# A change to a kernel

A Trainium2 kernel in Tile for eight cores. Each change is traced through the code before it is run; then its result is given, and at the end why.

## The inputs

From the reference program:

~~~python
D_MODEL = 1024
BATCH = 1
SEQ = 1024
DEPTH = 1
D_MIX = D_MODEL
ATTN_HEADS = 8
ATTN_HEAD_DIM = 64
ATTN_WIDTH = ATTN_HEADS * ATTN_HEAD_DIM
MLSTM_HEADS = 4
MLSTM_HEAD_DIM = 128
MLSTM_WIDTH = MLSTM_HEADS * MLSTM_HEAD_DIM
DILATED_PATTERNS = ((128, 1), (512, 4), (2048, 16))
ATTN_BLOCK = 128
ROPE_THETA = 500000.0
ROPE_DIM = ATTN_HEAD_DIM // 4
CONV_WIDTH = 4
MLSTM_CHUNK = 64
D_FF = 4 * D_MODEL
PLE_DIM = 256
RMS_EPS = 1e-6
IN_PROJ_WIDTH = 3 * ATTN_WIDTH + 4 * MLSTM_WIDTH + 2 * MLSTM_HEADS
kernel_name = "hymba_dilated_attn_mlstm_block"
_first_inputs = setup_float32
~~~

## The kernel

This version passes the check below. Parts that the changes do not touch are left out, as marked.

~~~python
import math
from contextlib import ExitStack
import numpy as np
import ml_dtypes
from concourse import bass, mybir
from concourse.kernels.custom_comms.operand import get_peer_info
from concourse.libnrt import PhysicalAddress, logical_to_physical_core_id
F32 = mybir.dt.float32
BF = mybir.dt.bfloat16
AF = mybir.ActivationFunctionType
OP = mybir.AluOpType
GROUPS = [list(range(8))]
ALL = ("core_a", "core_b", "hbm")
EPS = 1e-6
BIG = 30000.0
def input_shard_spec():
    return {
        "x": (None, ALL, None),
        "p": (None, None, ALL, None),
        "mlstm_norm_g": (None, ALL),
        "w_up": (None, None, "hbm"),
        "w_down": (None, "hbm", None),
    }
def _tables():
# ... lines 25 to 31 left out
    C = np.ones((128, 1024))
    S = np.zeros((128, 1024))
# ... lines 34 to 69 left out
def kernel(tc, ins, outs):
# ... lines 71 to 73 left out
    pid = nc.partition_id()
    def bc(ap, n):
        return ap.unsqueeze(len(ap.shape)).to_broadcast(list(ap.shape) + [n])
    def after(a, b):
        tc.add_manual_dep(a.ins, b.ins.name, mybir.DependencyInfo(mybir.DependencyClass.Sync, mybir.DependencyReason.DATA),
                          reason="queue depth")
    with (
        tc.sbuf_pool(name="p0", bufs=1, side="left") as p0,
        tc.sbuf_pool(name="wu", bufs=1, side="right") as wu,
        tc.psum_pool(name="pb", bufs=2) as pbig,
        tc.psum_pool(name="pm", bufs=4) as pmed,
        ExitStack() as stack,
    ):
        cur = []
        def T(shape, dt, name, tag=None):
            pool = p0 if name in P0 else cur[0]
            return pool.tile(shape, dt, name=name, tag=tag or name)
        pa_cm = tc.sbuf_pool(name="pa", bufs=1, side="left")
        cur.append(pa_cm.__enter__())
        wk_cm = tc.sbuf_pool(name="wk", bufs=2, side="left")
        wk = wk_cm.__enter__()
        bulk = []
        def load(dst, src, first=None):
            d = nc.sync.dma_start(out=dst, in_=src)
            if first is not None:
                after(d, first)
            if len(bulk) >= 3:
                after(d, bulk[-3])
            bulk.append(d)
        def pair_send(cc, sem, dst, src):
            for arm in tc.SwitchCoreId([mybir.EngineType.Pool], n=128):
                peer = PhysicalAddress.from_phys(logical_to_physical_core_id(arm.logical ^ 1))
                mask = get_peer_info(arm.pa, peer).peer_dma_mask
                cc.remote_dma(dst, src, remote_sem=sem, pid=peer.pnc, routing_id=peer.rid, dma_engine_mask=mask)
                cc.wait_inc(sem, bin(mask).count("1"), acquire=[dst])
        x_sb = T([128, 1024], BF, "x_sb")
        nc.sync.dma_start(out=x_sb[:], in_=ins["x"][0])
        gv = T([8, 128], BF, "gv")
        nc.sync.dma_start(out=gv[:], in_=ins["norm_mix_g"][0].rearrange("(k p) -> k p", p=128))
        tab = {}
        def table(n):
            h = tabs[n]
            tab[n] = T(list(h.shape), h.dtype, "t_" + n)
            return nc.sync.dma_start(out=tab[n][:], in_=h[:, :])
        table("early")
        w_in = ins["w_in"][0].rearrange("(k p) n -> p k n", p=128)
        wg = T([128, 8, 8], BF, "wg")
        nc.sync.dma_start(out=wg[:], in_=w_in[:, :, 3584:3592])
        wq = T([128, 8, 128], BF, "wq")
        wa = T([128, 8, 128], BF, "wa")
        wn = T([128, 8, 192], BF, "wn")
        o0 = 1536
        c64 = pid * 64
        c2 = pid // 2
        for dst, o in ((wq, o0), (wa, 0)):
            for a in range(2):
                nc.gpsimd.dma_start(out=dst[:, :, 64 * a : 64 * a + 64], in_=w_in[:, :, bass.ds(c64 + o + 512 * a, 64)])
        cw = T([4, 128], BF, "cw")
        cbr = T([1, 128], BF, "cbr")
        for a in range(2):
            nc.sync.dma_start(out=cw[:, 64 * a : 64 * a + 64], in_=ins["conv_w"][0][:, bass.ds(c64 + 512 * a, 64)])
            nc.sync.dma_start(out=cbr[:, 64 * a : 64 * a + 64], in_=ins["conv_b"][:, bass.ds(c64 + 512 * a, 64)])
        gb = T([128, 2], BF, "gb")
        nc.sync.dma_start(out=gb[:, 0:1], in_=ins["gate_b"][0, bass.ds(c2, 1)].partition_broadcast(128))
        nc.sync.dma_start(out=gb[:, 1:2], in_=ins["gate_b"][0, bass.ds(c2 + 4, 1)].partition_broadcast(128))
        ident = tab["early"][:, 0:128]
        ones = T([128, 128], F32, "ones")
        nc.vector.memset(ones[:], 1.0)
# ... lines 142 to 145 left out
        def rstd(dst, ss, n, k, name, m=1.0):
            ms = p0.tile([128, 4], F32, name=name)
            nc.vector.tensor_scalar(out=ms[:, 0:k], in0=ss, scalar1=m / n, scalar2=m * EPS, op0=OP.mult, op1=OP.add)
            nc.gpsimd.tensor_tensor(out=dst, in0=ms[:, 0:k], in1=mhalf[:, 0:k], op=OP.pow)
        man = {mybir.EngineType.PE, mybir.EngineType.Activation, mybir.EngineType.DVE}
        manual = tc.manual_schedule(engines=man)
        manual.__enter__()
        wz = T([128, 128], BF, "wz")
        nc.vector.memset(wz[:], 0.0)
        wps = pbig.tile([128, 1024], F32, name="b")
        def warm(n):
            for _ in range(n):
                nc.tensor.matmul(wps[:, 0:128], wz[:], wz[:], start=True, stop=True)
        warm(20)
        sqj = T([128, 1024], BF, "sqj")
        ss0 = T([128, 1], F32, "ss0")
        nc.scalar.activation(out=sqj[:], in_=x_sb[:], func=AF.Square, accum_out=ss0[:])
        gps = pmed.tile([128, 24], BF, name="m")
        nc.tensor.transpose(gps[:, 0:8], gv[:], ident[0:8, 0:8])
        gT = T([128, 8], F32, "gT")
        nc.vector.tensor_copy(out=gT[:], in_=gps[:, 0:8])
        ups = pmed.tile([128, 8, 128], BF, name="m")
        for k in range(8):
            nc.tensor.transpose(ups[:, k, :], x_sb[:, 128 * k : 128 * k + 128], ident)
        uo = T([128, 2, 4, 128], BF, "uo")
        nc.vector.tensor_tensor(out=uo[:, 0], in0=ups[:, 0:4, :], in1=bc(gT[:, 0:4], 128), op=OP.mult)
        for k in range(4):
            nc.scalar.mul(uo[:, 1, k, :], ups[:, 4 + k, :], gT[:, 4 + k : 5 + k])
# ... lines 174 to 177 left out
        wgf = T([128, 8, 8], F32, "wgf")
        nc.vector.tensor_tensor(out=wgf[:], in0=wg[:], in1=bc(gT[:], 8), op=OP.mult)
        wgh = T([128, 8, 2, 8], BF, "wgh")
        nc.vector.tensor_copy(out=wgh[:, :, 0, :], in_=wgf[:])
        nc.vector.tensor_tensor(out=wgh[:, :, 1, :], in0=wgf[:], in1=wgh[:, :, 0, :], op=OP.subtract)
        gap = pmed.tile([128, 16], F32, name="m")
        for k in range(8):
            nc.tensor.matmul(gap[:, 0:16], xT[:, k, :], wgh[:, k], start=(k == 0), stop=(k == 7))
        g16 = T([128, 16], F32, "g16")
        nc.vector.tensor_scalar_mul(g16[:], gap[:, 0:16], val[:, 0:1])
        nc.vector.tensor_tensor(out=val[:, 1:9], in0=g16[:, 0:8], in1=g16[:, 8:16], op=OP.add)
        hl = T([128, 2, 9], BF, "hl")
        nc.vector.tensor_copy(out=hl[:, 0, :], in_=val[:])
        nc.vector.tensor_tensor(out=hl[:, 1, :], in0=val[:], in1=hl[:, 0, :], op=OP.subtract)
        gx = T([128, 8, 3, 2], BF, "gx")
        nc.vector.tensor_copy(out=gx[:, :, 0, :], in_=hl[:, :, 0].unsqueeze(1).to_broadcast([128, 8, 2]))
        gx5 = gx[:].rearrange("p (h a) t l -> p h a t l", a=2)
        for a in range(2):
            for l in range(2):
                nc.vector.tensor_copy(out=gx5[:, :, a, 1:3, l], in_=hl[:, l, 1:9].rearrange("p (t h) -> p h t", t=2))
        warm(36)
        cps = pmed.tile([128, 8], BF, name="m")
        nc.tensor.transpose(cps[:, 0:4], cw[:], ident[0:4, 0:4])
        cwT = T([128, 4], F32, "cwT")
# ... lines 202 to 208 left out
        grx = T([128, 8, 6], BF, "grx")
        with tc.collective(replica_groups=GROUPS, alternate_barrier_sems=True, shared_outs=[uT[:], grx[:]], sems=3) as cc:
            incs, trig = [], []
            for h in range(2):
                incs.append(cc.remote_dma_broadcast_einops(uT[:, h], uo[:, h], remote_sem=cc.sems[h], repeat="R p k t -> S p R k t"))
            incs.append(cc.remote_dma_broadcast_einops(grx[:], gx[:].rearrange("p s t l -> p s (t l)"), remote_sem=cc.sems[2],
                                                       rearrange="R p S f -> S p R f"))
            got = []
            for h in range(2):
                got.append(cc.wait_inc(cc.sems[h], incs[h], acquire=[uT[:, h]]))
            got.append(cc.wait_inc(cc.sems[2], incs[2], acquire=[grx[:]]))
        after(table("f32s"), got[0])
        after(table("sel"), got[0])
# ... lines 222 to 231 left out
        w_out = wu.tile([128, 8, 1024], BF, name="w_out", tag="wog")
        for q in range(4):
            load(w_out[:, 2 * q : 2 * q + 2, :], ins["w_out"][0].rearrange("(k p) n -> p k n", p=128)[:, 2 * q : 2 * q + 2, :])
        gb3 = {}
        for n, src in (("g2b", "norm_mlp_g"), ("g3b", "norm_ple_g"), ("fg", None)):
            gb3[n] = T([128, 1024], BF, n)
            load(gb3[n][:], (ins[src][0] if src else ins["final_norm_g"][:]).partition_broadcast(128))
        w_up = []
        for q in range(4):
            w_up.append(wu.tile([128, 8, 512], BF, name=f"w_up{q}"))
            for h in range(2):
                load(w_up[q][:, 4 * h : 4 * h + 4, :],
                     ins["w_up"][0].rearrange("(k p) n -> p k n", p=128)[:, 4 * h : 4 * h + 4, 512 * q : 512 * q + 512])
        identf, tri = tab["f32s"][:, 0:128], tab["f32s"][:, 128:256]
        tps = [pbig.tile([128, 1024], F32, name="b") for _ in range(2)]
        def projT(w, ps, g):
            for h in range(2):
                for k in range(4):
                    nc.tensor.matmul(ps[:, 512 * h : 512 * h + 512], w[:, 4 * g + k, :], uT[:, g, 4 * h : 4 * h + 4, k, :],
                                     start=(g == 0 and k == 0), stop=(g == 1 and k == 3))
        projT(wq, tps[0], 0)
        projT(wa, tps[1], 0)
        v3 = T([128, 8, 3], F32, "v3")
        grx4 = grx[:].rearrange("p c (t l) -> p c t l", l=2)
        nc.vector.tensor_tensor(out=v3[:], in0=grx4[:, :, :, 0], in1=grx4[:, :, :, 1], op=OP.add)
        rt = v3[:, :, 0]
        rbc = T([128, 1024], F32, "rbc")
        for h in range(2):
            ps = pmed.tile([128, 512], F32, name="m")
            for i in range(4):
                c = 4 * h + i
                for l in range(2):
                    nc.tensor.matmul(ps[:, 128 * i : 128 * i + 128], grx[:, c, l : l + 1].to_broadcast([128, 128]), ident,
                                     start=(l == 0), stop=(l == 1))
            nc.scalar.copy(rbc[:, 512 * h : 512 * h + 512], ps[:])
        fi = T([128, 2, 8], F32, "fi")
        for a in (1, 0):
            nc.vector.tensor_scalar_add(fi[:, a, :], v3[:, :, 1 + a], gbf[:, a : a + 1])
        rh = T([128, 8], F32, "rh")
        nc.vector.tensor_scalar_mul(rh[:], rt, 0.5)
        ab = T([128, 8], F32, "ab")
        nc.scalar.activation(out=ab[:], in_=fi[:, 1, :], func=AF.Abs)
        nc.scalar.activation(out=ab[:], in_=ab[:], func=AF.Exp, scale=-1.0)
        nc.scalar.activation(out=ab[:], in_=ab[:], func=AF.Ln, bias=1.0)
        projT(wq, tps[0], 1)
        projT(wa, tps[1], 1)
        xq = T([128, 1028], BF, "xq")
        nc.vector.memset(xq[:, 0:4], 0.0)
        qkr = T([128, 1024], BF, "qkr")
        for h in range(2):
            sl = slice(512 * h, 512 * h + 512)
            nc.vector.tensor_tensor(out=xq[:, 4 + 512 * h : 516 + 512 * h], in0=tps[0][:, sl], in1=rbc[:, sl], op=OP.mult)
        lf = T([128, 8], F32, "lf")
        nc.vector.scalar_tensor_tensor(out=lf[:], in0=fi[:, 1, :], scalar=0.0, in1=ab[:], op0=OP.min, op1=OP.subtract)
        zero8 = T([128, 8], F32, "zero8")
        nc.gpsimd.memset(zero8[:], 0.0)
        th = T([128, 1024], F32, "th")
        qkT = T([128, 2, 1024], BF, "qkT")
        def conv(h):
            zc = pmed.tile([128, 512], F32, name="m")
            nc.tensor.matmul(zc[:], cbr[:], onesb[:], start=True, stop=False)
            for j in range(4):
                nc.tensor.matmul(zc[:], dg[:, j, :], xq[:, 512 * h + j + 1 : 512 * h + j + 513], start=False, stop=(j == 3))
            nc.scalar.activation(out=th[:, 512 * h : 512 * h + 512], in_=zc[:], func=AF.Tanh, scale=0.5)
            return zc
        def silu(h, zc):
            hs = slice(512 * h, 512 * h + 512)
            for a in range(2):
                sl = slice(64 * a, 64 * a + 64)
                nc.vector.scalar_tensor_tensor(out=qkT[0:64, a, hs], in0=th[sl, hs], scalar=1.0, in1=zc[sl, :],
                                               op0=OP.add, op1=OP.mult)
        V = T([128, 8, 129], BF, "V")
        nc.gpsimd.memset(V[:, :, 128:129], 1.0)
        og = T([128, 8, 64], F32, "og")
        def nat(b, dve):
            ps = pmed.tile([128, 2, 256], F32, name="m")
            for i in range(2):
                c = 2 * b + i
                for k in range(8):
                    nc.tensor.matmul(ps[:, i, 0:192], uT[:, k // 4, c, k % 4, :], wn[:, k, :], start=(k == 0), stop=(k == 7))
            for i in range(2):
                c = 2 * b + i
                nc.scalar.activation(out=og[:, c, :], in_=ps[:, i, 128:192], func=AF.Tanh, scale=rh[:, c : c + 1])
                if not dve:
                    nc.scalar.mul(V[:, c, 0:128], ps[:, i, 0:128], v3[:, c, 0:1])
            if dve:
                nc.vector.tensor_tensor(out=V[:, 2 * b : 2 * b + 2, 0:128], in0=ps[:, :, 0:128],
                                        in1=bc(v3[:, 2 * b : 2 * b + 2, 0], 128), op=OP.mult)
        zc0 = conv(0)
        zc1 = conv(1)
        bps = pmed.tile([128, 2, 8], F32, name="m")
        nc.tensor.matmul(bps[:, 0, :], tri, lf[:], start=True, stop=True)
        nc.tensor.matmul(bps[:, 1, :], ones[:], lf[:], start=True, stop=True)
        for h in range(2):
            sl = slice(512 * h, 512 * h + 512)
            nc.vector.tensor_tensor(out=qkr[:, sl], in0=tps[1][:, sl], in1=rbc[:, sl], op=OP.mult)
        silu(0, zc0)
        Bc = T([128, 2, 8], F32, "Bc")
        nc.vector.tensor_copy(out=Bc[:], in_=bps[:])
        inc8 = T([128, 8], F32, "inc8")
        nc.vector.tensor_tensor_scan(out=inc8[:], data0=Bc[:, 1, :], data1=zero8[:], initial=0.0, op0=OP.add, op1=OP.add)
        B = T([128, 8], F32, "B")
        nc.vector.tensor_tensor(out=B[:], in0=inc8[:], in1=Bc[:, 1, :], op=OP.subtract)
        nc.vector.tensor_tensor(out=B[:], in0=B[:], in1=Bc[:, 0, :], op=OP.add)
        a_ = T([128, 8], F32, "a_")
        nc.vector.tensor_tensor(out=a_[:], in0=fi[:, 0, :], in1=B[:], op=OP.subtract)
        silu(1, zc1)
        with tc.collective(replica_groups=GROUPS, alternate_barrier_sems=True, shared_outs=[qkT[64:128]], sems=1) as cc:
            pair_send(cc, cc.sems[0], qkT[64:128], qkT[0:64])
        rps = pbig.tile([128, 1024], F32, name="b")
        for h in range(2):
            nc.tensor.matmul(rps[:, 512 * h : 512 * h + 512], tab["early"][:, 128:256], qkr[:, 512 * h : 512 * h + 512], start=True, stop=True)
        aps = pmed.tile([128, 128], F32, name="m")
        nc.tensor.transpose(aps[0:8, :], a_[:], identf)
        aT = T([8, 128], F32, "aT")
        nc.vector.tensor_copy(out=aT[:], in_=aps[0:8, :])
        cm = T([8, 128], F32, "cm")
        nc.vector.tensor_tensor_scan(out=cm[:], data0=aT[:], data1=aT[:], initial=-3.0e38, op0=OP.max, op1=OP.max)
        d8 = T([8, 8], F32, "d8")
        nc.vector.tensor_scalar_mul(d8[:], identf[0:8, 0:8], cm[:, 127:128])
        nat(0, False)
        mps = pmed.tile([128, 2, 8], F32, name="m")
        nc.tensor.transpose(mps[:, 0, :], cm[:], identf[0:8, 0:8])
        nc.tensor.matmul(mps[:, 1, :], ones[0:8, :], d8[:], start=True, stop=True)
        rs = T([128, 1024], BF, "rs")
        qk = T([64, 2, 1024], BF, "qk")
        nc.gpsimd.tensor_tensor(out=qkr[:], in0=qkr[:], in1=tab["rope"][:, 128:1152], op=OP.mult)
        for h in range(2):
            hs = slice(512 * h, 512 * h + 512)
            nc.vector.tensor_tensor(out=rs[:, hs], in0=rps[:, hs], in1=tab["rope"][:, 1152 + 512 * h : 1664 + 512 * h], op=OP.mult)
        mm = T([128, 2, 8], F32, "mm")
        nc.vector.tensor_copy(out=mm[:], in_=mps[:])
        A9 = T([128, 9], F32, "A9")
        nc.gpsimd.memset(A9[:, 0:1], 0.0)
        nc.vector.tensor_tensor_scan(out=A9[:, 1:9], data0=mm[:, 1, :], data1=mm[:, 1, :], initial=0.0, op0=OP.max, op1=OP.max)
        apv = T([8, 8], F32, "apv")
        ap1 = T([8, 1], F32, "ap1")
        nc.vector.tensor_tensor(out=apv[:], in0=A9[0:8, 0:8], in1=identf[0:8, 0:8], op=OP.mult)
        nc.vector.reduce_sum(out=ap1[:], in_=apv[:], axis=mybir.AxisListType.X)
        Mr = T([8, 128], F32, "Mr")
        nc.vector.tensor_scalar_max(Mr[:], cm[:], ap1[:])
        Mh = T([8, 2, 128], BF, "Mh")
        nc.vector.tensor_copy(out=Mh[:, 0, :], in_=Mr[:])
        nc.vector.tensor_tensor(out=Mh[:, 1, :], in0=Mr[:], in1=Mh[:, 0, :], op=OP.subtract)
        for h in range(2):
            hs = slice(512 * h, 512 * h + 512)
            for a in range(2):
                sl = slice(64 * a, 64 * a + 64)
                nc.vector.tensor_tensor(out=qk[:, a, hs], in0=qkr[sl, hs], in1=rs[sl, hs], op=OP.add)
        M = T([128, 8], F32, "M")
        nc.vector.tensor_tensor(out=M[:], in0=mm[:, 0, :], in1=A9[:, 0:8], op=OP.max)
        ex = T([128, 4, 8], F32, "ex")
        nc.vector.tensor_tensor(out=ex[:, 0, :], in0=A9[:, 0:8], in1=M[:], op=OP.subtract)
        nc.vector.tensor_tensor(out=ex[:, 1, :], in0=a_[:], in1=A9[:, 1:9], op=OP.subtract)
        nc.vector.tensor_tensor(out=ex[:, 2, :], in0=A9[:, 0:8], in1=A9[:, 1:9], op=OP.subtract)
        lnf = math.log(4.0 * math.sqrt(128.0))
        nc.vector.scalar_tensor_tensor(out=ex[:, 3, :], in0=M[:], scalar=-1.0, in1=B[:], op0=OP.mult, op1=OP.subtract)
        nc.vector.tensor_scalar_add(ex[:, 3, :], ex[:, 3, :], lnf)
        nat(1, False)
        nc.scalar.activation(out=ex[:], in_=ex[:], func=AF.Exp)
        dec = T([128, 65, 7], F32, "dec")
        nc.gpsimd.memset(ex[:, 2, 0:1], 0.0)
        nc.gpsimd.tensor_copy(out=dec[:], in_=ex[:, 2, 0:7].unsqueeze(1).to_broadcast([128, 65, 7]))
        W = T([128, 8, 128], BF, "W")
        sel = tab["sel"][:].rearrange("c (a p) -> c a p", p=128)
        def wmask(b):
            ps = pmed.tile([128, 4, 128], F32, name="m")
            nc.tensor.matmul(ps[:], ident, tab["rope"][:, 0:128].unsqueeze(1).to_broadcast([128, 4, 128]), start=True, stop=False,
                             skip_group_check=True)
            for i in range(4):
                for l in range(2):
                    nc.tensor.matmul(ps[:, i, :], sel[:, 4 * b + i, :], Mh[:, l, :], start=False, stop=(l == 1), skip_group_check=True)
            for i in range(4):
                c = 4 * b + i
                nc.scalar.activation(out=W[:, c, :], in_=ps[:, i, :], func=AF.Exp, scale=-1.0, bias=a_[:, c : c + 1])
        snd_a = T([128, 8, 64], BF, "snd_a")
        snd_m = T([128, 8, 66], BF, "snd_m")
        st = {}
        def scores(c):
            n = 128 * (c + 1)
            ps = pbig.tile([128, 1024], F32, name="b")
            for a in range(0, n, 512):
                e = min(n, a + 512)
                nc.tensor.matmul(ps[:, a:e], qk[:, 0, 128 * c : 128 * c + 128], qk[:, 1, a:e], start=True, stop=True)
            sm = wk.tile([128, 1024], F32, name="sm")
            nm = wk.tile([128, 1], F32, name="nm")
            nc.vector.tensor_tensor_reduce(out=sm[:, 0:n], in0=ps[:, 0:n], in1=tab["lmask"][:, 1024 - n :], scale=-1.0,
                                           scalar=3.0e38, op0=OP.add, op1=OP.min, accum_out=nm[:])
            P = wk.tile([128, 1024], BF, name="P")
            den = wk.tile([128, 1], F32, name="den")
            nc.scalar.activation(out=P[:, 0:n], in_=sm[:, 0:n], func=AF.Exp, scale=-1.0, bias=nm[:], accum_out=den[:])
            st[c] = [P, den, None]
        def flip(c):
            pt = pmed.tile([128, 8, 128], BF, name="m")
            for a in range(c + 1):
                nc.tensor.transpose(pt[:, a, :], st[c][0][:, 128 * a : 128 * a + 128], ident)
            PT = wk.tile([128, 8, 128], BF, name="PT")
            nc.scalar.copy(PT[:, 0 : c + 1, :], pt[:, 0 : c + 1, :])
            st[c][2] = PT
        def mix(c):
            P, den, PT = st[c]
            rd = wk.tile([128, 1], F32, name="rd")
            nc.vector.reciprocal(out=rd[:], in_=den[:])
            ov = pmed.tile([128, 64], F32, name="m")
            for a in range(c + 1):
                nc.tensor.matmul(ov[:, 0:64], PT[:, a, :], V[:, a, 0:64], start=(a == 0), stop=(a == c))
            nc.vector.tensor_scalar_mul(snd_a[:, c, :], ov[:, 0:64], rd[:])
        qT, kT = qkT[:, 0, :], qkT[:, 1, :]
        kn = T([128, 8, 128], BF, "kn")
        vs = T([128, 8, 65], BF, "vs")
        PS = T([128, 8, 128], BF, "PS")
        Cb = T([128, 65, 7], BF, "Cb")
        num = T([128, 8, 65], F32, "num")
        D = T([128, 8], F32, "D")
# ... lines 446 to 448 left out
        def m_kn():
            kps = pmed.tile([128, 8, 128], BF, name="m")
            for c in range(8):
                nc.tensor.transpose(kps[:, c, :], kT[:, 128 * c : 128 * c + 128], ident)
            nc.scalar.copy(kn[:], kps[:])
        def m_ps(b):
            ps = pmed.tile([128, 4, 128], F32, name="m")
            for i in range(4):
                c = 4 * b + i
                nc.tensor.matmul(ps[:, i, :], kT[:, 128 * c : 128 * c + 128], qT[:, 128 * c : 128 * c + 128], start=True, stop=True)
            nc.vector.tensor_tensor(out=PS[:, 4 * b : 4 * b + 4, :], in0=ps[:], in1=W[:, 4 * b : 4 * b + 4, :], op=OP.mult)
        def m_state():
            ps = pmed.tile([128, 65, 7], F32, name="m")
            for c in range(7):
                nc.tensor.matmul(ps[:, :, c], kn[:, c, :], vs[:, c, :], start=True, stop=True)
            nc.vector.tensor_tensor_scan(out=Cb[:].rearrange("p e c -> p (e c)"), data0=dec[:].rearrange("p e c -> p (e c)"),
                                         data1=ps[:].rearrange("p e c -> p (e c)"), initial=0.0, op0=OP.mult, op1=OP.add)
        def m_pj(b):
            pj = pmed.tile([128, 4, 128], F32, name="m")
            for i in range(4):
                c = 4 * b + i
                nc.tensor.matmul(pj[:, i, 0:65], PS[:, c, :], V[:, c, 64:129], start=True, stop=True)
            nc.scalar.copy(num[:, 4 * b : 4 * b + 4, :], pj[:, :, 0:65])
        def m_out(b):
            pi = pmed.tile([128, 4, 128], F32, name="m")
            lo = 1 if b == 0 else 0
            for i in range(lo, 4):
                c = 4 * b + i
                nc.tensor.matmul(pi[:, i, 0:65], qT[:, 128 * c : 128 * c + 128], Cb[:, :, c - 1], start=True, stop=True)
            cs = slice(4 * b + lo, 4 * b + 4)
            nc.vector.tensor_tensor(out=h2q65[:, lo:4, :], in0=pi[:, lo:4, 0:65], in1=bc(ex[:, 0, cs], 65), op=OP.mult)
            nc.vector.tensor_tensor(out=num[:, cs, :], in0=num[:, cs, :], in1=h2q65[:, lo:4, :], op=OP.add)
            cs = slice(4 * b, 4 * b + 4)
            nc.vector.tensor_tensor(out=D[:, cs], in0=num[:, cs, 64], in1=ex[:, 3, cs], op=OP.max)
            nc.vector.scalar_tensor_tensor(out=D[:, cs], in0=num[:, cs, 64], scalar=-1.0, in1=D[:, cs], op0=OP.mult, op1=OP.max)
            nc.vector.reciprocal(out=D[:, cs], in_=D[:, cs])
            nc.vector.tensor_tensor(out=hh[:, cs, :], in0=num[:, cs, 0:64], in1=bc(D[:, cs], 64), op=OP.mult)
            nc.scalar.activation(out=h2q[:, cs, :], in_=hh[:, cs, :], func=AF.Square)
            nc.vector.tensor_tensor(out=snd_m[:, cs, 0:64], in0=hh[:, cs, :], in1=og[:, cs, :], op=OP.mult)
        def m_ss(b):
            cs = slice(4 * b, 4 * b + 4)
            nc.vector.reduce_sum(out=ssm[:, cs], in_=h2q[:, cs, :], axis=mybir.AxisListType.X)
            nc.vector.tensor_copy(out=snd_m[:, cs, 64], in_=ssm[:, cs])
            nc.vector.tensor_tensor(out=snd_m[:, cs, 65], in0=ssm[:, cs], in1=snd_m[:, cs, 64], op=OP.subtract)
        h2q65 = T([128, 4, 65], F32, "h2q65")
        scores(7)
        wmask(0)
        scores(6)
        nat(2, True)
        wmask(1)
        nat(3, True)
        nc.gpsimd.tensor_scalar(out=og[:], in0=og[:], scalar1=1.0, scalar2=0.5, op0=OP.add, op1=OP.mult)
        nc.gpsimd.tensor_tensor(out=og[:], in0=og[:], in1=mg[:].unsqueeze(1).to_broadcast([128, 8, 64]), op=OP.mult)
        flip(7)
        m_kn()
        nc.vector.tensor_tensor(out=vs[:], in0=V[:, :, 64:129], in1=bc(ex[:, 1, :], 65), op=OP.mult)
        flip(6)
        scores(5)
        mix(7)
        m_ps(0)
        mix(6)
        m_ps(1)
        flip(5)
        scores(4)
        m_state()
        m_pj(0)
        mix(5)
        flip(4)
        scores(3)
        m_pj(1)
        m_out(0)
        mix(4)
        flip(3)
        scores(2)
        m_out(1)
        mix(3)
        flip(2)
        scores(1)
        m_ss(0)
        m_ss(1)
        mix(2)
        flip(1)
        scores(0)
        mix(1)
        flip(0)
        mix(0)
        reca = T([128, 8, 64], BF, "reca")
        recm = T([128, 8, 66], BF, "recm")
        with tc.collective(replica_groups=GROUPS, alternate_barrier_sems=True, shared_outs=[reca[:], recm[:]], sems=2) as cc:
            for sem, dst, src in ((cc.sems[0], reca, snd_a), (cc.sems[1], recm, snd_m)):
                inc = cc.remote_dma_broadcast_einops(dst[:], src[:], remote_sem=sem, rearrange="R p S f -> S p R f")
                cc.wait_inc(sem, inc, acquire=[dst[:]])
        pps = pmed.tile([128, 2, 128], BF, name="m")
        for k in range(2):
# ... lines 543 to 546 left out
        for h in range(2):
            plp = pmed.tile([128, 512], F32, name="m")
# ... lines 549 to 553 left out
        pa_cm.__exit__(None, None, None)
        pb = stack.enter_context(tc.sbuf_pool(name="pbb", bufs=1, side="left", reuse_waits="tile"))
        cur[0] = pb
        w_dn = []
        for q in range(4):
            w_dn.append(pb.tile([128, 4, 1024], BF, name=f"w_dn{q}"))
# ... lines 560 to 572 left out
        for g, src in ((0, reca), (1, rm)):
            ps = pmed.tile([128, 4, 128], BF, name="m")
# ... lines 575 to 577 left out
        hp = [pbig.tile([128, 1024], F32, name="b") for _ in range(2)]
        hb = T([128, 1024], BF, "hb")
        h1 = T([128, 1024], F32, "h1")
        u2 = pb.tile([128, 2, 8, 128], BF, name="u2")
# ... lines 582 to 586 left out
        w_gt = wu.tile([128, 8, 1024], BF, name="w_gt", tag="wog")
# ... lines 588 to 590 left out
        for h in range(2):
# ... lines 592 to 594 left out
            ps = pmed.tile([128, 4, 128], BF, name="m")
# ... lines 596 to 598 left out
        with tc.collective(replica_groups=GROUPS, alternate_barrier_sems=True, shared_outs=[u2[:, 1]], sems=1) as cc:
# ... lines 600 to 604 left out
        nc.vector.reciprocal(out=r2[:], in_=r2[:])
        aT = pb.tile([128, 2, 16, 128], BF, name="aTm")
        for s in range(2):
            for b in range(4):
                ps = pmed.tile([128, 4, 128], F32, name="m")
# ... lines 610 to 612 left out
                rl = pb.tile([128, 4, 128], F32, name="rl", bufs=2)
                nc.scalar.activation(out=rl[:], in_=ps[:], func=AF.Relu)
                nc.vector.tensor_tensor(out=aT[:, s, 4 * b : 4 * b + 4, :], in0=rl[:], in1=rl[:], op=OP.mult)
        def down(s, yp, sl):
            for f in range(16):
                nc.tensor.matmul(yp[:, 0:512], aT[:, s, f, :], w_dn[f // 4][:, f % 4, sl], start=(f == 0), stop=(f == 15))
        ysn = pb.tile([128, 1024], F32, name="ysn")
        yrc = pb.tile([128, 1024], F32, name="yrc")
        for h in range(2):
            y1 = pbig.tile([128, 1024], F32, name="b")
# ... lines 623 to 625 left out
        with tc.collective(replica_groups=GROUPS, alternate_barrier_sems=True, shared_outs=[yrc[:]], sems=1) as cc:
            pair_send(cc, cc.sems[0], yrc[:], ysn[:])
        nc.vector.scalar_tensor_tensor(out=h1[:], in0=yrc[:], scalar=r2[:], in1=h1[:], op0=OP.mult, op1=OP.add)
        hb2 = pb.tile([128, 1024], BF, name="hb2")
        h2 = pb.tile([128, 1024], F32, name="h2")
        ss2 = T([128, 2], F32, "ss2")
        u3 = pb.tile([128, 8, 128], BF, name="u3")
        for h in range(2):
            sl = slice(512 * h, 512 * h + 512)
            yp = pbig.tile([128, 1024], F32, name="b")
# ... lines 636 to 639 left out
            ps = pmed.tile([128, 4, 128], BF, name="m")
# ... lines 641 to 647 left out
        gp = [pmed.tile([128, 512], F32, name="m") for _ in range(2)]
        tg = pb.tile([128, 1024], F32, name="tg")
# ... lines 650 to 665 left out
        ob = pb.tile([128, 2, 512], BF, name="ob")
# ... lines 667 to 669 left out
        oa = pb.tile([128, 2, 8, 512], BF, name="oa")
        with tc.collective(replica_groups=GROUPS, alternate_barrier_sems=True, shared_outs=[oa[:]], sems=2) as cc:
            incs = [cc.remote_dma_broadcast_einops(oa[:, h], ob[:, h], remote_sem=cc.sems[h], repeat="R p f -> S p R f") for h in range(2)]
            for h in range(2):
                cc.wait_inc(cc.sems[h], incs[h], acquire=[oa[:, h]])
        for h in range(2):
            nc.sync.dma_start(out=out[0].rearrange("(r p) f -> p r f", p=128)[:, :, 512 * h : 512 * h + 512], in_=oa[:, h])
~~~

## The check

Each version is built for the chip and then run in the instruction-level simulator with its race detector on. The run must end, and the outputs must be finite and agree with the reference within bounds. A version can fail by a data race, a semaphore race, a deadlock, NaN or inf, wrong values, a read of memory that it has not written, or a refusal by the build. The simulator fills memory that was never written with NaN and refuses most reads of bytes that still belong to an earlier tile. Tile gives a tile its slot at its first write; tiles of one tag take their slots in the order in which the code first writes them, while other ready work may be reordered; a deadlock over slots is found when the kernel is built. The race detector takes semaphore waits and drains, with what follows from them, as order. Queue order serves between TensorE's matmuls and transposes, except in the row-tile case below; on another engine it does not order a compute instruction's write after an earlier compute instruction's read, whatever the distance. It also counts as data races, when nothing orders them, two engines on one PSUM bank and 32-partition quadrant, reads included; two matmuls from different row tiles of one tiling mode into one bank and quadrant; and two Pool instructions in which different Q7 cores both read or both write the same 16 partitions, the cores being counted from each operand's start partition. A wait on an engine's compute instruction covers its earlier compute instructions. Most reads of SBUF or PSUM bytes last written under another tensor's name are refused, padding included.

## Change 1, to the kernel above

~~~diff
--- before.py
+++ after.py
@@ -90,7 +90,7 @@
             return pool.tile(shape, dt, name=name, tag=tag or name)
         pa_cm = tc.sbuf_pool(name="pa", bufs=1, side="left")
         cur.append(pa_cm.__enter__())
-        wk_cm = tc.sbuf_pool(name="wk", bufs=2, side="left")
+        wk_cm = tc.sbuf_pool(name="wk", bufs=3, side="left")
         wk = wk_cm.__enter__()
         bulk = []
         def load(dst, src, first=None):
@@ -108,26 +108,27 @@
                 cc.wait_inc(sem, bin(mask).count("1"), acquire=[dst])
         x_sb = T([128, 1024], BF, "x_sb")
         nc.sync.dma_start(out=x_sb[:], in_=ins["x"][0])
-        gv = T([8, 128], BF, "gv")
-        nc.sync.dma_start(out=gv[:], in_=ins["norm_mix_g"][0].rearrange("(k p) -> k p", p=128))
         tab = {}
         def table(n):
             h = tabs[n]
             tab[n] = T(list(h.shape), h.dtype, "t_" + n)
             return nc.sync.dma_start(out=tab[n][:], in_=h[:, :])
         table("early")
+        gv = T([8, 128], BF, "gv")
+        nc.sync.dma_start(out=gv[:], in_=ins["norm_mix_g"][0].rearrange("(k p) -> k p", p=128))
         w_in = ins["w_in"][0].rearrange("(k p) n -> p k n", p=128)
-        wg = T([128, 8, 8], BF, "wg")
-        nc.sync.dma_start(out=wg[:], in_=w_in[:, :, 3584:3592])
         wq = T([128, 8, 128], BF, "wq")
         wa = T([128, 8, 128], BF, "wa")
         wn = T([128, 8, 192], BF, "wn")
         o0 = 1536
         c64 = pid * 64
         c2 = pid // 2
-        for dst, o in ((wq, o0), (wa, 0)):
+        for dst, o in ((wa, 0), (wq, o0)):
             for a in range(2):
-                nc.gpsimd.dma_start(out=dst[:, :, 64 * a : 64 * a + 64], in_=w_in[:, :, bass.ds(c64 + o + 512 * a, 64)])
+                nc.sync.dma_start(out=dst[:, :, 64 * a : 64 * a + 64], in_=w_in[:, :, bass.ds(c64 + o + 512 * a, 64)])
+            if dst is wa:
+                wg = T([128, 8, 8], BF, "wg")
+                nc.sync.dma_start(out=wg[:], in_=w_in[:, :, 3584:3592])
         cw = T([4, 128], BF, "cw")
         cbr = T([1, 128], BF, "cbr")
         for a in range(2):
@@ -150,13 +151,13 @@
         man = {mybir.EngineType.PE, mybir.EngineType.Activation, mybir.EngineType.DVE}
         manual = tc.manual_schedule(engines=man)
         manual.__enter__()
-        wz = T([128, 128], BF, "wz")
+        wz = T([128, 512], BF, "wz")
         nc.vector.memset(wz[:], 0.0)
-        wps = pbig.tile([128, 1024], F32, name="b")
         def warm(n):
+            wps = pbig.tile([128, 1024], F32, name="b")
             for _ in range(n):
-                nc.tensor.matmul(wps[:, 0:128], wz[:], wz[:], start=True, stop=True)
-        warm(20)
+                nc.tensor.matmul(wps[:, 0:512], wz[:, 0:128], wz[:], start=True, stop=True)
+        warm(3)
         sqj = T([128, 1024], BF, "sqj")
         ss0 = T([128, 1], F32, "ss0")
         nc.scalar.activation(out=sqj[:], in_=x_sb[:], func=AF.Square, accum_out=ss0[:])
@@ -180,6 +181,7 @@
         wgh = T([128, 8, 2, 8], BF, "wgh")
         nc.vector.tensor_copy(out=wgh[:, :, 0, :], in_=wgf[:])
         nc.vector.tensor_tensor(out=wgh[:, :, 1, :], in0=wgf[:], in1=wgh[:, :, 0, :], op=OP.subtract)
+        warm(5)
         gap = pmed.tile([128, 16], F32, name="m")
         for k in range(8):
             nc.tensor.matmul(gap[:, 0:16], xT[:, k, :], wgh[:, k], start=(k == 0), stop=(k == 7))
@@ -195,7 +197,7 @@
         for a in range(2):
             for l in range(2):
                 nc.vector.tensor_copy(out=gx5[:, :, a, 1:3, l], in_=hl[:, l, 1:9].rearrange("p (t h) -> p h t", t=2))
-        warm(36)
+        warm(2)
         cps = pmed.tile([128, 8], BF, name="m")
         nc.tensor.transpose(cps[:, 0:4], cw[:], ident[0:4, 0:4])
         cwT = T([128, 4], F32, "cwT")
@@ -244,13 +246,13 @@
                      ins["w_up"][0].rearrange("(k p) n -> p k n", p=128)[:, 4 * h : 4 * h + 4, 512 * q : 512 * q + 512])
         identf, tri = tab["f32s"][:, 0:128], tab["f32s"][:, 128:256]
         tps = [pbig.tile([128, 1024], F32, name="b") for _ in range(2)]
-        def projT(w, ps, g):
-            for h in range(2):
+        def projT(w, ps, g, hs=(0, 1)):
+            for h in hs:
                 for k in range(4):
                     nc.tensor.matmul(ps[:, 512 * h : 512 * h + 512], w[:, 4 * g + k, :], uT[:, g, 4 * h : 4 * h + 4, k, :],
                                      start=(g == 0 and k == 0), stop=(g == 1 and k == 3))
+        projT(wa, tps[1], 0)
         projT(wq, tps[0], 0)
-        projT(wa, tps[1], 0)
         v3 = T([128, 8, 3], F32, "v3")
         grx4 = grx[:].rearrange("p c (t l) -> p c t l", l=2)
         nc.vector.tensor_tensor(out=v3[:], in0=grx4[:, :, :, 0], in1=grx4[:, :, :, 1], op=OP.add)
@@ -273,16 +275,10 @@
         nc.scalar.activation(out=ab[:], in_=fi[:, 1, :], func=AF.Abs)
         nc.scalar.activation(out=ab[:], in_=ab[:], func=AF.Exp, scale=-1.0)
         nc.scalar.activation(out=ab[:], in_=ab[:], func=AF.Ln, bias=1.0)
-        projT(wq, tps[0], 1)
         projT(wa, tps[1], 1)
         xq = T([128, 1028], BF, "xq")
-        nc.vector.memset(xq[:, 0:4], 0.0)
+        nc.gpsimd.memset(xq[:, 0:4], 0.0)
         qkr = T([128, 1024], BF, "qkr")
-        for h in range(2):
-            sl = slice(512 * h, 512 * h + 512)
-            nc.vector.tensor_tensor(out=xq[:, 4 + 512 * h : 516 + 512 * h], in0=tps[0][:, sl], in1=rbc[:, sl], op=OP.mult)
-        lf = T([128, 8], F32, "lf")
-        nc.vector.scalar_tensor_tensor(out=lf[:], in0=fi[:, 1, :], scalar=0.0, in1=ab[:], op0=OP.min, op1=OP.subtract)
         zero8 = T([128, 8], F32, "zero8")
         nc.gpsimd.memset(zero8[:], 0.0)
         th = T([128, 1024], F32, "th")
@@ -317,15 +313,12 @@
             if dve:
                 nc.vector.tensor_tensor(out=V[:, 2 * b : 2 * b + 2, 0:128], in0=ps[:, :, 0:128],
                                         in1=bc(v3[:, 2 * b : 2 * b + 2, 0], 128), op=OP.mult)
-        zc0 = conv(0)
-        zc1 = conv(1)
+        lf = T([128, 8], F32, "lf")
+        nc.vector.scalar_tensor_tensor(out=lf[:], in0=fi[:, 1, :], scalar=0.0, in1=ab[:], op0=OP.min, op1=OP.subtract)
         bps = pmed.tile([128, 2, 8], F32, name="m")
         nc.tensor.matmul(bps[:, 0, :], tri, lf[:], start=True, stop=True)
         nc.tensor.matmul(bps[:, 1, :], ones[:], lf[:], start=True, stop=True)
-        for h in range(2):
-            sl = slice(512 * h, 512 * h + 512)
-            nc.vector.tensor_tensor(out=qkr[:, sl], in0=tps[1][:, sl], in1=rbc[:, sl], op=OP.mult)
-        silu(0, zc0)
+        projT(wq, tps[0], 1, (0,))
         Bc = T([128, 2, 8], F32, "Bc")
         nc.vector.tensor_copy(out=Bc[:], in_=bps[:])
         inc8 = T([128, 8], F32, "inc8")
@@ -335,30 +328,36 @@
         nc.vector.tensor_tensor(out=B[:], in0=B[:], in1=Bc[:, 0, :], op=OP.add)
         a_ = T([128, 8], F32, "a_")
         nc.vector.tensor_tensor(out=a_[:], in0=fi[:, 0, :], in1=B[:], op=OP.subtract)
-        silu(1, zc1)
-        with tc.collective(replica_groups=GROUPS, alternate_barrier_sems=True, shared_outs=[qkT[64:128]], sems=1) as cc:
-            pair_send(cc, cc.sems[0], qkT[64:128], qkT[0:64])
-        rps = pbig.tile([128, 1024], F32, name="b")
-        for h in range(2):
-            nc.tensor.matmul(rps[:, 512 * h : 512 * h + 512], tab["early"][:, 128:256], qkr[:, 512 * h : 512 * h + 512], start=True, stop=True)
         aps = pmed.tile([128, 128], F32, name="m")
         nc.tensor.transpose(aps[0:8, :], a_[:], identf)
+        projT(wq, tps[0], 1, (1,))
+        for h in range(2):
+            sl = slice(512 * h, 512 * h + 512)
+            nc.vector.tensor_tensor(out=qkr[:, sl], in0=tps[1][:, sl], in1=rbc[:, sl], op=OP.mult)
         aT = T([8, 128], F32, "aT")
         nc.vector.tensor_copy(out=aT[:], in_=aps[0:8, :])
         cm = T([8, 128], F32, "cm")
         nc.vector.tensor_tensor_scan(out=cm[:], data0=aT[:], data1=aT[:], initial=-3.0e38, op0=OP.max, op1=OP.max)
         d8 = T([8, 8], F32, "d8")
         nc.vector.tensor_scalar_mul(d8[:], identf[0:8, 0:8], cm[:, 127:128])
-        nat(0, False)
+        rps = pbig.tile([128, 1024], F32, name="b")
+        for h in range(2):
+            nc.tensor.matmul(rps[:, 512 * h : 512 * h + 512], tab["early"][:, 128:256], qkr[:, 512 * h : 512 * h + 512], start=True, stop=True)
         mps = pmed.tile([128, 2, 8], F32, name="m")
         nc.tensor.transpose(mps[:, 0, :], cm[:], identf[0:8, 0:8])
         nc.tensor.matmul(mps[:, 1, :], ones[0:8, :], d8[:], start=True, stop=True)
+        for h in range(2):
+            sl = slice(512 * h, 512 * h + 512)
+            nc.vector.tensor_tensor(out=xq[:, 4 + 512 * h : 516 + 512 * h], in0=tps[0][:, sl], in1=rbc[:, sl], op=OP.mult)
+        nat(0, True)
+        zc0 = conv(0)
+        zc1 = conv(1)
         rs = T([128, 1024], BF, "rs")
         qk = T([64, 2, 1024], BF, "qk")
-        nc.gpsimd.tensor_tensor(out=qkr[:], in0=qkr[:], in1=tab["rope"][:, 128:1152], op=OP.mult)
         for h in range(2):
             hs = slice(512 * h, 512 * h + 512)
             nc.vector.tensor_tensor(out=rs[:, hs], in0=rps[:, hs], in1=tab["rope"][:, 1152 + 512 * h : 1664 + 512 * h], op=OP.mult)
+        nc.vector.tensor_tensor(out=qkr[:], in0=qkr[:], in1=tab["rope"][:, 128:1152], op=OP.mult)
         mm = T([128, 2, 8], F32, "mm")
         nc.vector.tensor_copy(out=mm[:], in_=mps[:])
         A9 = T([128, 9], F32, "A9")
@@ -373,25 +372,10 @@
         Mh = T([8, 2, 128], BF, "Mh")
         nc.vector.tensor_copy(out=Mh[:, 0, :], in_=Mr[:])
         nc.vector.tensor_tensor(out=Mh[:, 1, :], in0=Mr[:], in1=Mh[:, 0, :], op=OP.subtract)
-        for h in range(2):
-            hs = slice(512 * h, 512 * h + 512)
-            for a in range(2):
-                sl = slice(64 * a, 64 * a + 64)
-                nc.vector.tensor_tensor(out=qk[:, a, hs], in0=qkr[sl, hs], in1=rs[sl, hs], op=OP.add)
-        M = T([128, 8], F32, "M")
-        nc.vector.tensor_tensor(out=M[:], in0=mm[:, 0, :], in1=A9[:, 0:8], op=OP.max)
-        ex = T([128, 4, 8], F32, "ex")
-        nc.vector.tensor_tensor(out=ex[:, 0, :], in0=A9[:, 0:8], in1=M[:], op=OP.subtract)
-        nc.vector.tensor_tensor(out=ex[:, 1, :], in0=a_[:], in1=A9[:, 1:9], op=OP.subtract)
-        nc.vector.tensor_tensor(out=ex[:, 2, :], in0=A9[:, 0:8], in1=A9[:, 1:9], op=OP.subtract)
-        lnf = math.log(4.0 * math.sqrt(128.0))
-        nc.vector.scalar_tensor_tensor(out=ex[:, 3, :], in0=M[:], scalar=-1.0, in1=B[:], op0=OP.mult, op1=OP.subtract)
-        nc.vector.tensor_scalar_add(ex[:, 3, :], ex[:, 3, :], lnf)
-        nat(1, False)
-        nc.scalar.activation(out=ex[:], in_=ex[:], func=AF.Exp)
-        dec = T([128, 65, 7], F32, "dec")
-        nc.gpsimd.memset(ex[:, 2, 0:1], 0.0)
-        nc.gpsimd.tensor_copy(out=dec[:], in_=ex[:, 2, 0:7].unsqueeze(1).to_broadcast([128, 65, 7]))
+        for a in range(2):
+            sl = slice(64 * a, 64 * a + 64)
+            nc.vector.tensor_tensor(out=qk[:, a, :], in0=qkr[sl, :], in1=rs[sl, :], op=OP.add)
+        nat(1, True)
         W = T([128, 8, 128], BF, "W")
         sel = tab["sel"][:].rearrange("c (a p) -> c a p", p=128)
         def wmask(b):
@@ -417,25 +401,32 @@
             nm = wk.tile([128, 1], F32, name="nm")
             nc.vector.tensor_tensor_reduce(out=sm[:, 0:n], in0=ps[:, 0:n], in1=tab["lmask"][:, 1024 - n :], scale=-1.0,
                                            scalar=3.0e38, op0=OP.add, op1=OP.min, accum_out=nm[:])
+            st[c] = [sm, nm, None, None]
+        def expo(c):
+            n = 128 * (c + 1)
+            sm, nm = st[c][:2]
             P = wk.tile([128, 1024], BF, name="P")
             den = wk.tile([128, 1], F32, name="den")
             nc.scalar.activation(out=P[:, 0:n], in_=sm[:, 0:n], func=AF.Exp, scale=-1.0, bias=nm[:], accum_out=den[:])
-            st[c] = [P, den, None]
+            st[c] = [P, den, None, None]
         def flip(c):
             pt = pmed.tile([128, 8, 128], BF, name="m")
             for a in range(c + 1):
                 nc.tensor.transpose(pt[:, a, :], st[c][0][:, 128 * a : 128 * a + 128], ident)
+            st[c][2] = pt
+        def unload(c):
             PT = wk.tile([128, 8, 128], BF, name="PT")
-            nc.scalar.copy(PT[:, 0 : c + 1, :], pt[:, 0 : c + 1, :])
-            st[c][2] = PT
-        def mix(c):
-            P, den, PT = st[c]
-            rd = wk.tile([128, 1], F32, name="rd")
-            nc.vector.reciprocal(out=rd[:], in_=den[:])
+            nc.scalar.copy(PT[:, 0 : c + 1, :], st[c][2][:, 0 : c + 1, :])
+            st[c][3] = PT
+        def pv(c):
             ov = pmed.tile([128, 64], F32, name="m")
             for a in range(c + 1):
-                nc.tensor.matmul(ov[:, 0:64], PT[:, a, :], V[:, a, 0:64], start=(a == 0), stop=(a == c))
-            nc.vector.tensor_scalar_mul(snd_a[:, c, :], ov[:, 0:64], rd[:])
+                nc.tensor.matmul(ov[:, 0:64], st[c][3][:, a, :], V[:, a, 0:64], start=(a == 0), stop=(a == c))
+            st[c][2] = ov
+        def fin(c):
+            rd = wk.tile([128, 1], F32, name="rd")
+            nc.vector.reciprocal(out=rd[:], in_=st[c][1][:])
+            nc.vector.tensor_scalar_mul(snd_a[:, c, :], st[c][2][:, 0:64], rd[:])
         qT, kT = qkT[:, 0, :], qkT[:, 1, :]
         kn = T([128, 8, 128], BF, "kn")
         vs = T([128, 8, 65], BF, "vs")
@@ -492,46 +483,88 @@
             nc.vector.tensor_tensor(out=snd_m[:, cs, 65], in0=ssm[:, cs], in1=snd_m[:, cs, 64], op=OP.subtract)
         h2q65 = T([128, 4, 65], F32, "h2q65")
         scores(7)
+        silu(0, zc0)
+        silu(1, zc1)
+        with tc.collective(replica_groups=GROUPS, alternate_barrier_sems=True, shared_outs=[qkT[64:128]], sems=1) as cc:
+            pair_send(cc, cc.sems[0], qkT[64:128], qkT[0:64])
+        expo(7)
+        scores(6)
+        M = T([128, 8], F32, "M")
+        nc.vector.tensor_tensor(out=M[:], in0=mm[:, 0, :], in1=A9[:, 0:8], op=OP.max)
+        ex = T([128, 4, 8], F32, "ex")
+        nc.vector.tensor_tensor(out=ex[:, 0, :], in0=A9[:, 0:8], in1=M[:], op=OP.subtract)
+        nc.vector.tensor_tensor(out=ex[:, 1, :], in0=a_[:], in1=A9[:, 1:9], op=OP.subtract)
+        nc.vector.tensor_tensor(out=ex[:, 2, :], in0=A9[:, 0:8], in1=A9[:, 1:9], op=OP.subtract)
+        lnf = math.log(4.0 * math.sqrt(128.0))
+        nc.vector.scalar_tensor_tensor(out=ex[:, 3, :], in0=M[:], scalar=-1.0, in1=B[:], op0=OP.mult, op1=OP.subtract)
+        nc.vector.tensor_scalar_add(ex[:, 3, :], ex[:, 3, :], lnf)
+        nat(2, True)
+        flip(7)
+        expo(6)
+        nc.scalar.activation(out=ex[:], in_=ex[:], func=AF.Exp)
+        dec = T([128, 65, 7], F32, "dec")
+        nc.gpsimd.memset(ex[:, 2, 0:1], 0.0)
+        nc.gpsimd.tensor_copy(out=dec[:], in_=ex[:, 2, 0:7].unsqueeze(1).to_broadcast([128, 65, 7]))
+        unload(7)
+        scores(5)
         wmask(0)
-        scores(6)
-        nat(2, True)
-        wmask(1)
         nat(3, True)
         nc.gpsimd.tensor_scalar(out=og[:], in0=og[:], scalar1=1.0, scalar2=0.5, op0=OP.add, op1=OP.mult)
         nc.gpsimd.tensor_tensor(out=og[:], in0=og[:], in1=mg[:].unsqueeze(1).to_broadcast([128, 8, 64]), op=OP.mult)
-        flip(7)
+        flip(6)
+        expo(5)
+        nc.vector.tensor_tensor(out=vs[:], in0=V[:, :, 64:129], in1=bc(ex[:, 1, :], 65), op=OP.mult)
+        unload(6)
+        scores(4)
+        pv(7)
+        fin(7)
         m_kn()
-        nc.vector.tensor_tensor(out=vs[:], in0=V[:, :, 64:129], in1=bc(ex[:, 1, :], 65), op=OP.mult)
-        flip(6)
-        scores(5)
-        mix(7)
+        flip(5)
+        expo(4)
+        unload(5)
+        scores(3)
+        wmask(1)
         m_ps(0)
-        mix(6)
+        pv(6)
+        fin(6)
+        flip(4)
+        expo(3)
+        unload(4)
         m_ps(1)
-        flip(5)
-        scores(4)
         m_state()
+        scores(2)
+        pv(5)
+        fin(5)
+        flip(3)
         m_pj(0)
-        mix(5)
-        flip(4)
-        scores(3)
+        expo(2)
+        unload(3)
+        scores(1)
         m_pj(1)
         m_out(0)
-        mix(4)
-        flip(3)
-        scores(2)
+        pv(4)
+        fin(4)
+        flip(2)
+        expo(1)
+        unload(2)
+        scores(0)
         m_out(1)
-        mix(3)
-        flip(2)
-        scores(1)
+        pv(3)
+        fin(3)
+        flip(1)
+        expo(0)
+        unload(1)
         m_ss(0)
+        pv(2)
+        fin(2)
+        flip(0)
         m_ss(1)
-        mix(2)
-        flip(1)
-        scores(0)
-        mix(1)
-        flip(0)
-        mix(0)
+        unload(0)
+        pv(1)
+        fin(1)
+        pv(0)
+        fin(0)
+        warm(4)
         reca = T([128, 8, 64], BF, "reca")
         recm = T([128, 8, 66], BF, "recm")
         with tc.collective(replica_groups=GROUPS, alternate_barrier_sems=True, shared_outs=[reca[:], recm[:]], sems=2) as cc:
~~~

### Trace

1. Hunks in order.
 - `wk` goes from 2 to 3 buffers (tags sm, nm, P, den, PT, rd).
 - `gv`, `wg`, `wa`, `wq` loads are reordered. The four `wq`/`wa` loads move from `nc.gpsimd` to `nc.sync`.
 - `wz` becomes [128,512]. `warm` takes a fresh tag `b` tile per call, with counts 3, 5, 2 and, at the end, 4.
 - `projT` gains `hs`, `wa` is projected first, and the second half of `wq` is split.
 - `xq[:, 0:4]` is zeroed on Pool. The `xq`, `lf`, `bps`, `aps`, `rps`, `mps`, `conv` and `nat` blocks are permuted, and `nat(0)` and `nat(1)` take the DVE branch.
 - The rope product on `qkr` moves from Pool to DVE, and the `qk` adds become two.
 - `M`, `ex`, `dec`, `silu` and the pair collective move behind `scores(7)`.
 - `scores`/`flip`/`mix` split into `scores`, `expo`, `flip`, `unload`, `pv`, `fin`, with a new order of calls.

2. Space. One more `wk` buffer costs sm 4096 + P 2048 + PT 2048 plus three small tiles, about 8.1 KiB; `wz` adds 768 B. Printed left-side tiles come to very roughly 105 KiB before `wk`, with guesses at the table shapes; `wk` is now about 24 KiB and `wu` 48 KiB. Left-out tiles prevent an exact total, but the printed sum is some 30 KiB below the roughly 208 KiB the Trainium skill's SBUF page gives as usable. No overflow is visible.

3. Loads. Can SP take the dynamic offset? `cw` is already loaded by `nc.sync.dma_start` at `bass.ds(c64 + 512 * a, 64)`, so SP already evaluates `pid`. There is no cast (BF to BF), so HWDGE is legal. Offsets stay o + 512a + 64·pid. Runs are 64 elements, 128·8 = 1024 per DMA, far below the 65,535 per-engine limit. `if dst is wa:` is true on the first trip, so `wg` is bound before `wgf` reads it. Could SP block on `after(table("f32s"), got[0])` ahead of `wg`? `wg` is traced earlier and has no wait, whereas the table becomes ready only after the collective. It stays behind.

4. `warm`. The output `wps[:, 0:512]` is 2048 B, one bank; the stationary operand is [128,128] and the moving one [128,512], the legal maximum. `wz` is fully cleared by `nc.vector.memset(wz[:], 0.0)`. The three early calls take `b` slots 0, 1, 0, written only by TensorE. Nothing reads them, so each is released at its own last matmul. `warm(4)` reads `wz` before `pa_cm.__exit__`, so those bytes are still its own.

5. Tag `b`, two slots. First writes: warm, warm, warm, tps[1], tps[0], rps, then scores 7 to 0, warm.
 - `tps` is now written in the opposite order to its creation; the slot comes at the first write, so this is harmless.
 - `rps` needs tps[1] gone. Its last reader is `in0=tps[1][:, sl]` into `qkr`, which precedes the `rps` matmuls in code and needs only `projT(wa, tps[1], 1)` and `rbc`, both earlier.
 - `scores(7)` needs tps[0], last read by the `xq` products, earlier.
 - `scores(6)` needs rps, last read by the `rs` products, earlier.
 - `scores(5)` needs the tile of 7, read by its own reduce. The same holds to `scores(0)`.

6. Split accumulation. tps[0] h=0 and h=1 lie in separate 2 KiB banks. g=0 opens each with start at k=0; the later calls with `(0,)` and `(1,)` add k=0..3 and stop. In between, PE writes only `m` tiles and tps[1], so no `first_mm` touches these banks. `xq` reads after both calls.

7. Tag `m`, four slots, in the manual order: bps, aps, mps, nat0, zc0, zc1, nat1, nat2, pt7, wmask0, nat3, pt6, ov7, kps, pt5, and so on. Do the long-lived `zc0`, `zc1` close a cycle?
 - At `zc1` the unreleased ones by code position are mps, nat0 (readers already traced), zc0: three at most.
 - At nat1, `nc.vector.tensor_copy(out=mm[:], in_=mps[:])` has been traced, leaving zc0 and zc1.
 - `silu(0, zc0)` and `silu(1, zc1)` come before nat2.
 - pt7 is held over no other `m` allocation before `unload(7)`; pt3 is held over `m_pj(0)`; pt0 over no `m` tile before `unload(0)`, since ov2 is read first by `fin(2)`.
 Every slot needed is released by instructions earlier in code, and PE, ACT and DVE all follow code order, so no cycle forms.

8. `wk` slots, three. `den`: expo 7, 6, 5 fill three. `expo(4)` follows `fin(7)`, `expo(3)` follows `fin(6)`, `expo(2)` follows `fin(5)`, `expo(1)` follows `fin(4)`, `expo(0)` follows `fin(3)`. Exactly three are live at each peak. With the old two this would have stuck; with three it closes. `sm` and `nm` are read by `expo(c)` before `scores(c-2)`. `P` is read in `flip(c)` shortly after. PT: 7 and 6 are live until `pv(7)`; 5 follows; at most two or three.

9. The `st` fields. `expo` rebinds [P, den, None, None]; `flip` puts pt in [2]; `unload` reads [2] and puts PT in [3]; `pv` reads [3] and puts ov in [2]; `fin` reads [1] and [2]. For c=7, middle c=4 and c=0 the calls come as scores, expo, flip, unload, pv, fin. `pv(0)` follows `unload(0)`. No index meets None.

10. `xq`. Conv h=0 reads columns 1..515, h=1 513..1027. Columns 1..3 come from `nc.gpsimd.memset(xq[:, 0:4], 0.0)`, 4..1027 from the two DVE products, all traced before `conv(0)`. The Pool operand is in SBUF and legal, and the column ranges do not overlap.

11. Rope on DVE. `qkr` is overwritten in place after `rps` matmuls read it; Tile records that write-after-read, and the `rs` products before it already depend on those matmuls. Inputs `qkr` and the rope table both start at partition 0. In the adds, `qkr[sl, :]` and `rs[sl, :]` start together at 0 or 64, so the two-quadrant hazard is absent; the output is [64,1024] as the inputs.

12. `nat(0, True)`, `nat(1, True)`. ACT reads `ps[:, i, 128:192]` and DVE reads `ps[:, :, 0:128]` in one bank. Is that a collision? They belong to one tile, and Tile serializes same-bank accesses by two engines within a tensor. Shapes [128,2,128] match the broadcast of `v3`. V column 128 is still set by Pool, and `vs` and `pv` read V after `nat(3)`.

13. Moved mLSTM pieces. `ex` is filled in rows 0..3, then exponentiated, then Pool zeroes `ex[:, 2, 0:1]` and copies `dec`. First readers: `vs` after, `m_state` after, `m_out` after. `wmask(1)` precedes `m_ps(0)` and `m_ps(1)`; `m_ps(1)` precedes `m_pj(1)`; `m_state` precedes `m_out(0)`; both `m_out` precede their `m_ss`. `og` scaling stays after `nat(3)`.

14. Pair collective. Its source is complete after `silu(1, zc1)`; the consumer `m_kn` comes later and reads both halves of `qkT`. `wait_inc(..., acquire=[dst])` goes with the send, one semaphore as before. Could Pool stall in it and hold up its own trigger? Before it Pool owes, among others, the memsets of `xq`, `zero8`, `V` and `A9`, none of which waits for the send. After it `ex`/`dec`/`og` feed nothing the peer's send needs. The sequence of collectives, hence the alternation of barrier semaphores, is unchanged.

15. Row tiles. Every matmul and transpose operand here starts at partition 0 (`qk` K=64, `sel` K=8, `cbr` K=1), so slot reuse brings no new distinct row-tile start into one bank.

16. Weighing. No fault was followed to a failure. The riskiest new access is the ACT write of `den`/`P` in `expo(4)`, at the third-buffer limit; `fin(7)` before it, with `bufs=3`, closes it. Next are `zc0`/`zc1` held across nat1, closed by the `mm` copy traced before nat1. What remains is space and left-out lines. The forecast is that the version will pass.

Verdict before the run: it passes the check (chance of passing: 83 in 100).

### Result

The version passed the check.

## Why change 1 passed

A near version deadlocked:

~~~text
concourse.bass_interp.DeadlockException: Deadlock detected!
Tile b_281 (needed by I-291, InstMatmult from kernel.py::252) is waiting for a slot of tag 'b' (without tag= or offset=, a tile's tag is its name) of pool 'pb' (bufs=2); all of that tag's slots are held by b_153, b_282.
If the tiles on a line above must be live at the same time, raise bufs= for their tag or give some of them another tag.
Core 0, ins I-292, InstMatmult from kernel.py::252 deadlocked waiting for instruction I-291, InstMatmult from kernel.py::252 to start in instruction I-292
[cut]
~~~

From that version to this one:

~~~diff
--- before.py
+++ after.py
@@ -154,6 +154,6 @@
         wz = T([128, 512], BF, "wz")
         nc.vector.memset(wz[:], 0.0)
-        wps = pbig.tile([128, 1024], F32, name="b")
         def warm(n):
+            wps = pbig.tile([128, 1024], F32, name="b")
             for _ in range(n):
                 nc.tensor.matmul(wps[:, 0:512], wz[:, 0:128], wz[:], start=True, stop=True)
~~~

The place that could most easily have broken is tag `b` of pool `pb`, which has two slots. The changed `warm` writes such a tile in four places, the last being `warm(4)` after `fin(0)`.

In this version `wps = pbig.tile([128, 1024], F32, name="b")` stands inside `def warm(n)`. Each call has its own tile, whose only accesses are that call's matmuls. It can be released after the last of them, so when `projT(wa, tps[1], 0)` and `projT(wq, tps[0], 0)` first write the two `tps` tiles, both slots can become free.

In the near version the one line stood before `def warm(n)`. The single tile then lived from `warm(3)` to `warm(4)`, at the end of the attention phase, and held one slot throughout. The message fits: `b_281`, needed by a matmul, waits while the slots "are held by b_153, b_282". Line 252 is the matmul in `projT`, so `b_281` and `b_282`, created one after the other, are `tps[0]` and `tps[1]`; `tps[1]` already holds a slot because `wa` is projected first. The older holder, `b_153`, is the shared `wps`, the tile of this tag that the near version creates before them. The release of `wps` needed `warm(4)`, which stands later in the manually ordered PE stream than the blocked matmul.

The deciding rule is that a tile keeps its slot until its last access. The message names only the holders; the pair of runs bears the rule out, since moving that one line ends the deadlock.

On a chip. No chip run of this version is shown, and a pass in the simulator leaves that open.

The trace in hindsight. The forecast was right. Step 4 decided it: "Nothing reads them, so each is released at its own last matmul", with step 5 carrying the two-slot count through `rps` and the scores. The near run confirms this as the sensitive place, although step 16 ranked `den`/`P` and `zc0`/`zc1` as riskier.

Step 8's counts of three `den` tiles in code order recount correctly, but its "With the old two this would have stuck" is false by the printed code. With two slots `expo(5)` would wait for `fin(7)`, and `fin(7)` needs `pv(7)` and `unload(7)`, none of which depends on `expo(5)` or stands behind it on its own engine. The later pairs go the same way, so two slots would cost waiting and close no cycle. The forecast did not rest on this.

Step 2 rested on guessed table shapes and left-out tiles. The pass settles its doubt about space, and the slot doubts of steps 7 and 8 in the build.

To carry over. When a helper that writes a pool tile gains a call much later in a manually scheduled stream, check whether the tile is created once outside it or once per call, and count the slots held between first and last call.
